# A change to a kernel

A Trainium2 kernel in raw Bass. Each change is traced through the code before it is run; then its result is given, and at the end why.

## The inputs

From the reference program:

~~~python
D_MODEL = 1024
BATCH = 1
SEQ = 1024
DEPTH = 1
CHUNK = 64
QUERY_BLOCK = 128
FOX_HEAD_DIM = 64
N_FOX_HEADS = (D_MODEL // 2) // FOX_HEAD_DIM
D_FOX = N_FOX_HEADS * FOX_HEAD_DIM
GDN_HEAD_DIM = 128
N_GDN_HEADS = (D_MODEL // 2) // GDN_HEAD_DIM
D_GDN = N_GDN_HEADS * GDN_HEAD_DIM
D_MIX = D_FOX + D_GDN
CONV_K = 4
D_FF = 4 * D_MODEL
EPS = 1e-6
PROJ_SIZES = (D_FOX, D_FOX, D_FOX, N_FOX_HEADS, D_GDN, D_GDN, D_GDN, N_GDN_HEADS, N_GDN_HEADS, D_GDN)
D_PROJ = sum(PROJ_SIZES)
kernel_name = "fox_gdn_hymba_sandwich_block"
_drawn_inputs = setup_inputs
def setup_inputs(seed: int = 0) -> dict:
    key = jax.random.key(seed)
    ks = jax.random.split(key, 16)
    f32 = jnp.float32
    def gain(k, n):
        return 1.0 + 0.1 * jax.random.normal(k, (n,), f32)
    x = jax.random.normal(ks[0], (BATCH, SEQ, D_MODEL), f32)
    pre_mix_norm = gain(ks[1], D_MODEL)
    w_in = jax.random.normal(ks[2], (D_MODEL, D_PROJ), f32) * D_MODEL ** -0.5
    fox_f_bias = 3.0 + 0.5 * jax.random.normal(ks[3], (N_FOX_HEADS,), f32)
    fox_out_norm = gain(ks[4], FOX_HEAD_DIM)
    gdn_conv_w = jax.random.normal(ks[5], (CONV_K, 3 * D_GDN), f32) * CONV_K ** -0.5
    gdn_a_log = jnp.log(jax.random.uniform(ks[6], (N_GDN_HEADS,), f32, 1.0, 16.0))
    dt = jnp.exp(jax.random.uniform(ks[7], (N_GDN_HEADS,), f32, np.log(1e-3), np.log(1e-1)))
    gdn_dt_bias = dt + jnp.log(-jnp.expm1(-dt))
    gdn_out_norm = gain(ks[8], GDN_HEAD_DIM)
    w_out = jax.random.normal(ks[9], (D_MIX, D_MODEL), f32) * D_MIX ** -0.5
    post_mix_norm = gain(ks[10], D_MODEL)
    pre_mlp_norm = gain(ks[11], D_MODEL)
    w_up = jax.random.normal(ks[12], (D_MODEL, D_FF), f32) * D_MODEL ** -0.5
    w_down = jax.random.normal(ks[13], (D_FF, D_MODEL), f32) * D_FF ** -0.5
    post_mlp_norm = gain(ks[14], D_MODEL)
    return {"x": x, "pre_mix_norm": pre_mix_norm, "w_in": w_in, "fox_f_bias": fox_f_bias,
            "fox_out_norm": fox_out_norm, "gdn_conv_w": gdn_conv_w, "gdn_a_log": gdn_a_log,
            "gdn_dt_bias": gdn_dt_bias, "gdn_out_norm": gdn_out_norm, "w_out": w_out,
            "post_mix_norm": post_mix_norm, "pre_mlp_norm": pre_mlp_norm, "w_up": w_up,
            "w_down": w_down, "post_mlp_norm": post_mlp_norm}
def setup_inputs(seed=0):
    import zlib
    import numpy as np
    out = dict(_drawn_inputs(seed))
    spreads = {}
    factors = {}
    for name, (base, spread) in spreads.items():
        noise = np.random.default_rng([zlib.crc32(name.encode()), seed]).standard_normal(out[name].shape)
        drawn = base * np.exp(spread * noise) if base else spread * noise
        out[name] = __import__('jax').numpy.asarray(drawn.astype(out[name].dtype))
    for name, factor in factors.items():
        out[name] = (out[name] * factor).astype(out[name].dtype)
    return out
~~~

## The kernel

This version passes the check below. Parts that the changes do not touch are left out, as marked.

~~~python
from contextlib import ExitStack
import concourse.bass as bass
from concourse import mybir
F32 = mybir.dt.float32
F32R = mybir.dt.float32r
BF16 = mybir.dt.bfloat16
ALU = mybir.AluOpType
ACT = mybir.ActivationFunctionType
AX_X = mybir.AxisListType.X
P = 128
SEQ = 1024
D = 1024
KT = D // P
NT = SEQ // P
HALF = SEQ // 2
D_FF = 4 * D
FT = D_FF // P
CHUNK = 64
NCHUNK = SEQ // CHUNK
FOX_HEADS, FOX_DIM = 8, 64
# ... lines 21 to 23 left out
TAPS = 4
EPS = 1e-6
# ... lines 26 to 36 left out
CQ, CK, CV, CZ = range(4)
ROW_CUM, ROW_BETA, ROW_G, ROW_REST = 0, 32, 64, 96
BETA, MINUS_G, G_EXP, G_REST = range(4)
# ... lines 40 to 55 left out
PREP_UNITS = [(0, 10), (0, 11), (0, 12), (0, 13), (1, 0), (1, 1), (1, 2), (1, 3)]
SCAN_UNITS = [4, 5, 6, 7, 8, 9]
# ... lines 58 to 64 left out
        for _ in range(count):
# ... lines 66 to 93 left out
def numbered(names):
    return {name: n + 1 for n, name in enumerate(names)}
FILLS = [s for s in PREP_FILLS if s[0] not in ("gl", "decay")]
FILL = numbered(FILLS)
# ... lines 98 to 111 left out
    elif _w in ACT_READS:
        _act.append(_s)
    elif _w in DVE_READS:
# ... lines 115 to 155 left out
def build(nc, x, pre_mix_norm, w_in, fox_f_bias, fox_out_norm, gdn_conv_w, gdn_a_log,
# ... lines 157 to 163 left out
    with ExitStack() as ctx:
        def sem(name):
            return ctx.enter_context(nc.semaphore(name))
# ... lines 167 to 169 left out
        def banks(first, count=1):
            return ps[:, first * 512:(first + count) * 512]
# ... lines 172 to 177 left out
        big_hi = big.enter_context(nc.sbuf_tensor("big_hi", [P, KT, SEQ], F32R, side="right"))
# ... lines 179 to 330 left out
        TAIL_HALF = NT + NT // 2
# ... lines 332 to 336 left out
        def bank(f):
# ... lines 338 to 345 left out
        def placed(name, at, shape, dt=F32):
            return nc.alloc_sbuf_tensor_at(name, shape, dt, offset=at)
        HT = NT // 2
        HK = KT // 2
        FP = FT // 2
        act_dram = nc.dram_tensor("act_dram", (8, FP, P, HALF), F32, kind="Internal").ap()
        xn_dram = nc.dram_tensor("xn_dram", (SEQ, D), F32, kind="Internal").ap()
# ... lines 353 to 359 left out
        x_t = [placed(f"x_t{s}", 118912 + 4096 * s, [P, D]) for s in range(2)]
        y_buf = [placed(f"y_buf{s}", 127104 + 4096 * s, [P, D]) for s in range(2)]
        post_mix_row = placed("post_mix_row", 135296, [P, D])
        pre_mlp_row = placed("pre_mlp_row", 139392, [P, D])
        halves = placed("halves", 143488, [P, 2])
# ... lines 365 to 370 stand in the diff
        bt_raw = {6: h_raw[:, 0:HK, :], 7: h_t3[:, :, :], 5: h_t1[:, :, :], 4: h_raw[:, HK:KT, :], 3: h_b22[:, :, :]}
        w_top = w_raw
# ... lines 373 to 381 left out
        c22 = [placed(f"c22_{s}", 94336 + 2048 * s, [P, HALF]) for s in range(2)]
        c21 = [placed(f"c21_{s}", 98432 + 2048 * s, [P, HALF]) for s in range(2)]
# ... lines 384 to 390 stand in the diff
        db_lo = [placed(f"db_lo{s}", at + 6144, [P, HALF], F32R) for s, at in enumerate(D_AT)]
        wd = {(0, 0): placed("wd11", 45184, [P, FP, HALF]), (1, 0): placed("wd21", 147424, [P, FP, HALF]),
# ... lines 393 to 401 stand in the diff
        late_loaded = sem("late_loaded")
        x_late_loaded = [sem(f"x_late_loaded{s}") for s in range(2)]
# ... lines 404 to 408 left out
        o_square = sem("o_square")
        o_mean = sem("o_mean")
        o_power = sem("o_power")
# ... lines 412 to 427 left out
        up_done = sem("up_done")
        p1_copied = sem("p1_copied")
        c11_relu = sem("c11_relu")
        c11_ready = sem("c11_ready")
        c_step = sem("c_step")
# ... lines 433 to 439 stand in the diff
        d_done = sem("d_done")
# ... lines 441 to 447 stand in the diff
        SLOT_LOADS = [loads_before(GDN_HEADS, KT - 2) + NT // 2, loads_before(GDN_HEADS, KT - 1) + NT // 2]
        W_OUT_SPLIT = gemm_block(GDN_HEADS, KT)
        def head_loop_over(eng):
            eng.wait_ge(stored, 32 + 32 * GDN_HEADS)
        def mixed_banks(t):
            return banks(6, 2) if t == 1 else fox_s
        def out_banks(t):
            return banks(2 * (t % 2), 2)
        NPRE = 3
        BEFORE = [(0, 1), (1, 1), (0, 2), (1, 2), (2, 1), (2, 2)]
        UP_ORDER = list(BEFORE)
        SPLIT_ORDER = list(BEFORE)
        def up_turns(f):
            return (6, 7, 5, 4, 3) if f < NPRE else (1, 6, 7, 5, 2, 4, 3)
        for f in range(FP):
            SPLIT_ORDER += [(f, i) for i in up_turns(f)]
            UP_ORDER += [(f, i) for i in ((1, 6, 2, 7, 5, 4, 3) if f == FP - 1 else up_turns(f))]
        UP, SPLIT = numbered(UP_ORDER), numbered(SPLIT_ORDER)
# ... lines 466 to 474 left out
        def splits_after(f, i):
            if f + 1 == FP:
                return ()
            count, target = SPLIT[(0, 3)], 0
            for g in range(f + 1):
                for j in up_turns(g):
                    count = max(count, target)
                    target = SPLIT[(g + 1, j)] if (g + 1, j) not in BEFORE else 0
                    if (g, j) == (f, i):
                        return SPLIT_ORDER[count:max(count, target)]
        S_ORDER = (5, 6, 7, 3)
# ... lines 486 to 494 left out
        def c_count(f, what):
            return 8 * f + C_ORDER.index(what) + 1
# ... lines 497 to 499 left out
        BT = numbered(BT_ORDER)
        BT_COLS = (slice(0, 3 * P), slice(3 * P, 4 * P))
        def up_weights(f, i):
# ... lines 503 to 510 left out
            return s_w[:, S_ORDER.index(i), :, :]
        def wait_up_weights(eng, f, i):
            if i in (1, 2):
                first = (f, i) in BEFORE
                eng.wait_ge(top_loaded[top_slot(f, first)], 16 * top_count(f, first))
            elif i == 4:
# ... lines 517 to 542 stand in the diff
            sp.dma_start(x_in[0][:, :], x[0:P, :]).then_inc(x_loaded[0], 16)
            sp.dma_start(pre_row[:, :], pre_mix_norm.rearrange("(a d) -> a d", a=1).to_broadcast([P, D])).then_inc(pre_row_loaded, 16)
# ... lines 545 to 673 left out
            def store_act(f, i):
# ... lines 675 to 677 left out
                elif i == 2:
                    sp.wait_ge(c_step, c_count(f, "c21r"))
                elif i == 1:
                    sp.wait_ge(c11_ready, f + 1)
                else:
                    tile = s_act[i]
                    sp.wait_ge(act_sums, 4 * f + (7, 5, 6, 3).index(i) + 1)
                sp.dma_start(act_dram[i, f, :, :], tile[:, :]).then_inc(act_stored[f % 2], 16)
# ... lines 686 to 690 left out
            def load_a(n):
                p, kf = divmod(n, FP)
                if n >= 4:
                    sp.wait_ge(d_lo_ready, 2 * (n - 4) + 2)
                if p == 0:
# ... lines 696 to 742 stand in the diff
        def _(act):
            def unit(u, jn):
# ... lines 745 to 747 left out
                src = gemm_ps[:, act_out]
                if b == NB - 1:
                    act.wait_ge(gemm_done, g * 2 + n + 1)
                    for hh in range(2):
                        hr = head_rows(hh)
                        nc.scalar.activation(k_split[hh][hr, act_out], src[hr, :], ACT.Copy).then_inc(k_hi_ready, 1)
# ... lines 754 to 756 left out
                if b in CONV_BLOCKS:
                    idx = 2 * CONV_BLOCKS.index(b) + n
# ... lines 759 to 765 left out
                else:
                    act.wait_ge(gemm_done, g * 2 + n + 1)
                    dst = {0: v_fox[:, act_out], 1: c_raw[:, CZ, act_out], 5: q_fox[:, act_out]}[b]
# ... lines 769 to 1050 left out
            for f in range(FP):
                for i in up_turns(f):
                    if i == 1:
                        p1_out(f)
                    elif i == 2:
                        c11_out(f)
# ... lines 1057 to 1063 stand in the diff
                    act.wait_ge(u_lo_ready, SPLIT[(FP - 1, 4)])
# ... lines 1065 to 1105 stand in the diff
                g = gemm_block(jn, b)
                dve.wait_ge(w_hi_ready, g + 1)
                dve.wait_ge(w_lo_ready, g)
                nc.vector.tensor_tensor(w_lo[slot_of(b)][:, :, :], w_raw[slot_of(b)][:, :, :], w_hi[slot_of(b)][:, :, :].bitcast(F32),
                                        ALU.subtract).then_inc(w_lo_ready, 1)
            def head_taps_copy(jn):
                src = conv_all[:, :].rearrange("p (t k h) -> p t k h", t=TAPS, k=3)[:, :, :, bass.ds(jn, 1)]
                nc.vector.tensor_copy(taps[:, :, :], src.rearrange("p t k h -> p t (k h)")).then_inc(head_taps, 1)
            def unit(u, jn, first_tap=0, last_tap=TAPS - 1):
                b, n = u // 2, u % 2
                if b == NB - 1:
                    cols = slice(n * HALF, (n + 1) * HALF)
                    for hh in range(2):
                        hr, other = head_rows(hh), head_rows(1 - hh)
                        dve.wait_ge(k_hi_ready, (jn * 4 + 2 * n) + hh + 1)
                        step = nc.vector.tensor_tensor(k_split[hh][other, cols], gemm_ps[hr, cols], k_split[hh][hr, cols].bitcast(F32), ALU.subtract)
# ... lines 1122 to 1127 left out
                dst = c_raw[:, kind, n * HALF:(n + 1) * HALF]
# ... lines 1129 to 1137 left out
            def x_lo_part(t):
                dve.wait_ge(x_hi, t + 1)
                cols = slice(t * P, (t + 1) * P)
# ... lines 1141 to 1343 left out
            def t3_part(t):
                cols = slice((t - HT) * P, (t - HT + 1) * P)
# ... lines 1346 to 1366 left out
            def up_lo(f, i):
                r = ring_of(f, i)
                dve.wait_ge(u_hi_ready, SPLIT[(f, i)])
                nc.vector.tensor_tensor(ring_lo[r][:, :, :], up_weights(f, i), ring_hi[r][:, :, :].bitcast(F32), ALU.subtract).then_inc(u_lo_ready, 1)
            def bt_lo_part(i, part):
                cols = BT_COLS[part]
                dve.wait_ge(bt_hi_ready, BT[(i, part)])
                nc.vector.tensor_tensor(bt_lo[i][:, :, cols], bt_raw[i][:, :, cols], bt_hi[i][:, :, cols].bitcast(F32), ALU.subtract).then_inc(bt_lo_ready, 1)
# ... lines 1375 to 1388 left out
            up_lo(0, 1)
            t1_part(NT - 2)
            out_mean(NT - 1, 0)
            up_lo(1, 1)
# ... lines 1393 to 1395 left out
            up_lo(0, 2)
            out_mean(NT - 1, 1)
            up_lo(1, 2)
# ... lines 1399 to 1414 stand in the diff
            def relu_square(f, what, tile):
                dve.wait_ge(c_step, c_count(f, what) - 1)
                nc.vector.scalar_tensor_tensor(out=tile[:, :], in0=tile[:, :], scalar=0.0, in1=tile[:, :], op0=ALU.max, op1=ALU.mult).then_inc(c_step, 1)
            def c_out(f, i):
                dve.wait_ge(up_done, UP[(f, i)])
                if i == 6:
                    dve.wait_ge(p1_copied, f + 1)
                    psum_add(f, "u2", "b", p1_buf[f % 3][:, :], u2_buf[:, :])
                elif i == 7:
                    dve.wait_ge(c_step, c_count(f, "u2"))
                    psum_add(f, "u3", "c", u2_buf[:, :], u3_buf[:, :])
                elif i == 5:
                    if f >= 2:
                        dve.wait_ge(act_sums, 4 * (f - 2) + 4)
                        dve.wait_ge(act_stored[f % 2], 112 * (f // 2))
                    dve.wait_ge(c_step, c_count(f, "u3"))
                    psum_add(f, "c22", "d", u3_buf[:, :], c22[f % 2][:, :])
                    relu_square(f, "c22r", c22[f % 2])
                elif i == 4:
                    psum_add(f, "c21", "c", u2_buf[:, :], c21[f % 2][:, :])
                    relu_square(f, "c21r", c21[f % 2])
# ... lines 1436 to 1500 stand in the diff
            nc.gpsimd.memset(row_bias[:, :], 0.0).then_inc(params_cleared, 1)
# ... lines 1502 to 1585 left out
            def power(n):
                col = (n // 2 + NT * (n % 2)) if n < 2 * NT else n
                pool.wait_ge(o_mean, n + 1)
                nc.gpsimd.tensor_tensor(o_rs[:, col:col + 1], o_ms[:, col:col + 1], halves[:, 0:1], ALU.pow).then_inc(o_power, 1)
            def t24_part(t):
                cols = slice((t - HT) * P, (t - HT + 1) * P)
# ... lines 1592 to 1596 left out
            def s_part(f, i):
                top, bot = w_top[f % 2], w_bot[f % 2]
                a11, a12, a21, a22 = top[:, 0:HK, :], top[:, HK:KT, :], bot[:, 0:HK, :], bot[:, HK:KT, :]
                dst = s_w[:, S_ORDER.index(i), :, :]
# ... lines 1601 to 1614 left out
            def act_sum_part(f):
# ... lines 1616 to 1623 left out
                nc.gpsimd.tensor_tensor(s_act[6][:, :], s_act[5][:, :], a11, ALU.subtract).then_inc(act_sums, 1)
                pool.wait_ge(act_sums, 4 * f + 3)
                nc.gpsimd.tensor_tensor(s_act[3][:, :], a12, s_act[6][:, :], ALU.subtract).then_inc(act_sums, 1)
            for t in range(NT):
                power(2 * t)
                if t > HT:
                    t24_part(t - 1)
                power(2 * t + 1)
# ... lines 1632 to 1639 left out
            for f in range(FP):
                if f + 2 < FP:
# ... lines 1642 to 1682 stand in the diff
                rhs_hi = big_hi[:, k, n * HALF:(n + 1) * HALF]
                rhs_lo = big_lo[:, k, n * HALF:(n + 1) * HALF]
                acc = banks(n)
                nc.tensor.matmul(acc, w_hi[s][:, k, :], rhs_hi, start=(k == 0), stop=False)
                nc.tensor.matmul(acc, w_hi[s][:, k, :], rhs_lo, start=False, stop=False)
                last = nc.tensor.matmul(acc, w_lo[s][:, k, :], rhs_hi, start=False, stop=(k == KT - 1))
                if k == KT - 1:
                    last.then_inc(gemm_done, 1)
# ... lines 1691 to 1708 left out
            for t in range(NT):
# ... lines 1710 to 1712 left out
                for k in range(KT):
                    last = nc.tensor.transpose(banks(2 + 2 * (t % 2), 2)[:, k * P:(k + 1) * P], x_n[t % 2][:, k * P:(k + 1) * P], ident)
# ... lines 1715 to 1726 left out
            for t in range(NT):
                last = nc.tensor.transpose(banks(2, 2)[:, t * P:(t + 1) * P], gate_rows[:, t * P:(t + 1) * P], ident)
# ... lines 1729 to 1732 left out
            def four_products(f, lhs, rhs):
                for i in range(4):
                    last = nc.tensor.matmul(bank(f)[:, i * P:(i + 1) * P], lhs(i), rhs(i), start=True, stop=True)
                last.then_inc(filled, 1)
            def four_turned(f, src):
                for i in range(4):
                    last = nc.tensor.transpose(bank(f)[:, i * P:(i + 1) * P], src(i), ident)
# ... lines 1740 to 1892 left out
            for t in range(NT):
# ... lines 1894 to 1898 left out
                for n in range(2):
                    acc = banks(2 * (t % 2) + n)
                    cols = slice(n * HALF, (n + 1) * HALF)
                    for k in range(KT):
                        nc.tensor.matmul(acc, m_hi[t % 2][:, k, :], big_hi[:, k, cols], start=(k == 0), stop=False)
                        nc.tensor.matmul(acc, m_hi[t % 2][:, k, :], big_lo[:, k, cols], start=False, stop=False)
                        last = nc.tensor.matmul(acc, m_lo[t % 2][:, k, :], big_hi[:, k, cols], start=False, stop=(k == KT - 1))
# ... lines 1906 to 1908 left out
            def up(f, i):
                first = i in (1, 6, 7, 5)
                r = ring_of(f, i)
                acc = {1: "a", 2: "a", 6: "b", 7: "c", 4: "c", 5: "d", 3: "d"}[i]
                acc = banks((0, 4, 5)[f]) if (f, i) in BEFORE else c_bank(f, acc)
# ... lines 1914 to 1938 left out
                elif i == 1:
                    pe.wait_ge(c11_relu, f - 1)
                elif i == 6:
                    pe.wait_ge(c_step, c_count(f - 2, "u2"))
                elif i == 7:
                    pe.wait_ge(c_step, c_count(f - 2, "c21"))
                else:
                    pe.wait_ge(c_step, c_count(f - 2, "c12"))
                if f == 0 and i in (4, 3):
                    pe.wait_ge(bt_lo_ready, BT[(i, 1)])
                for k in range(HK):
                    nc.tensor.matmul(acc, ring_hi[r][:, k, :], b_hi[:, k, :], start=(first and k == 0), stop=False, skip_group_check=True)
                    nc.tensor.matmul(acc, ring_hi[r][:, k, :], b_lo[:, k, :], start=False, stop=False, skip_group_check=True)
                    last = nc.tensor.matmul(acc, ring_lo[r][:, k, :], b_hi[:, k, :], start=False, stop=(k == HK - 1), skip_group_check=True)
                last.then_inc(up_done, 1)
# ... lines 1954 to 1956 left out
                up(f, i)
# ... lines 1958 to 1982 stand in the diff
                    if m == 0:
                        pe.wait_ge(d_lo_ready, 2 * n + 2)
                    last = d_product(n, m, False, n == NSTEP - 1)
                last.then_inc(d_tile_done, 1)
_INS = ['x', 'pre_mix_norm', 'w_in', 'fox_f_bias', 'fox_out_norm', 'gdn_conv_w', 'gdn_a_log', 'gdn_dt_bias', 'gdn_out_norm',
        'w_out', 'post_mix_norm', 'pre_mlp_norm', 'w_up', 'w_down', 'post_mlp_norm']
_OUTS = [((1, SEQ, D), 'float32')]
# ... lines 1990 to 2024 left out
~~~

## The check

Each version is built for the chip and then run in the instruction-level simulator with its race detector on. The run must end, and the outputs must be finite and agree with the reference within bounds. A version can fail by a data race, a semaphore race, a deadlock, NaN or inf, wrong values, a read of memory that it has not written, or a refusal by the build. The simulator fills memory that was never written with NaN and refuses most reads of bytes that still belong to an earlier tile.

## Change 1, to the kernel above

~~~diff
--- before.py
+++ after.py
@@ -365,6 +365,7 @@
         o_ss = placed("o_ss", 143520, [P, 3 * NT])
         o_ms = placed("o_ms", 143616, [P, 3 * NT])
         o_rs = placed("o_rs", 143712, [P, 3 * NT])
+        top_ss = placed("top_ss", 143808, [P, HT])
         BT_AT = {6: 147424, 7: 163808, 5: 180192, 4: 196576, 3: 212960}
         bt_hi = {i: placed(f"bt_hi{i}", at, [P, HK, HALF], F32R) for i, at in BT_AT.items()}
         bt_lo = {i: placed(f"bt_lo{i}", at + 8192, [P, HK, HALF], F32R) for i, at in BT_AT.items()}
@@ -384,7 +385,7 @@
         c12 = [placed(f"c12_{s}", 102528 + 2048 * s, [P, HALF]) for s in range(2)]
         s_act = {i: placed(f"s_act{i}", 106624 + 2048 * n, [P, HALF]) for n, i in enumerate((7, 5, 6, 3))}
         a_raw = [placed(f"a_raw{s}", 20608 + 2048 * s, [P, HALF]) for s in range(4)]
-        D_AT = (28800, 36992, 180192, 188384, 196576, 204768)
+        D_AT = (28800, 36992, 127104, 77952, 86144, 94336, 102528)
         da_hi = [placed(f"da_hi{s}", at, [P, HALF], F32R) for s, at in enumerate(D_AT)]
         da_lo = [placed(f"da_lo{s}", at + 2048, [P, HALF], F32R) for s, at in enumerate(D_AT)]
         db_hi = [placed(f"db_hi{s}", at + 4096, [P, HALF], F32R) for s, at in enumerate(D_AT)]
@@ -393,9 +394,7 @@
               (1, 1): placed("wd22", 180192, [P, FP, HALF]), (0, 1): placed("wd12", 77952, [P, FP, HALF])}
         c_bot = placed("c_bot", 110720, [P, HT, D])
         c_top = placed("c_top", 212960, [P, HT, D])
-        t_tmp = [placed(f"t_tmp{s}", 127104 + 2048 * s, [P, HALF]) for s in range(2)]
-        u_buf = placed("u_buf", 131200, [P, HT, HALF])
-        sq_buf = [placed(f"sq_buf{s}", 131200 + 4096 * s, [P, D]) for s in range(2)]
+        sq_buf = placed("sq_buf", 135296, [P, D])
         post_mlp_row = placed("post_mlp_row", 139392, [P, D])
         xn_top = placed("xn_top", 45184, [P, HT, D])
         xn_bot = placed("xn_bot", 61568, [P, HT, D])
@@ -433,7 +432,7 @@
         act_sums = sem("act_sums")
         act_stored = [sem(f"act_stored{s}") for s in range(2)]
         a_loaded = [sem(f"a_loaded{s}") for s in range(4)]
-        wd_loaded = [sem(f"wd_loaded{s}") for s in range(8)]
+        wd_loaded = [sem(f"wd_loaded{s}") for s in range(18)]
         t_ready = sem("t_ready")
         d_hi_ready = sem("d_hi_ready")
         d_lo_ready = sem("d_lo_ready")
@@ -441,7 +440,9 @@
         d_tile_done = sem("d_tile_done")
         evac_act = sem("evac_act")
         evac_dve = sem("evac_dve")
-        evac_pool = sem("evac_pool")
+        p1_tile_done = sem("p1_tile_done")
+        top_weighted = sem("top_weighted")
+        top_sum = sem("top_sum")
         final_step = sem("final_step")
         final_ready = sem("final_ready")
         out_stored = sem("out_stored")
@@ -517,26 +518,36 @@
                 eng.wait_ge(bot_loaded[f % 2], 16 * (f // 2 + 1))
             else:
                 eng.wait_ge(s_ready, s_count(f, i))
-        PASSES = (1, 2, 3, 7, 5, 6, 4)
+        PASSES = (1, 2, 6, 7, 5, 4, 3)
+        SET_OF = (0, 0, 1, 0, 1, 0, 1)
         NSTEP = len(PASSES) * FP
         LAST = 4
-        WD_ORDER = ((0, 0), (1, 0), (1, 1), (0, 1))
-        WD_AHEAD = 6
-        FINAL_Z = 3 * HT
-        FINAL_V = 5 * HT
+        NSLOT = 3
+        WD_GROUPS = [((0, 0), a, b) for a, b in ((0, 1), (1, 2), (2, 4), (4, 8), (8, 12), (12, 16))]
+        WD_GROUPS += [(q, a, a + 4) for a in range(0, FP, 4) for q in ((1, 0), (1, 1), (0, 1))]
+        WD_FIRST = 3
         def d_slot(n):
-            return n % 2 if n < NSTEP - LAST else 2 + n - (NSTEP - LAST)
+            return n % NSLOT if n < NSTEP - LAST else NSLOT + n - (NSTEP - LAST)
         def d_bank(p, m):
-            return banks(4 * (p % 2) + m)
+            return banks(4 * SET_OF[p] + m)
         def wd_wait(eng, quadrant, kf):
-            j = WD_ORDER.index(quadrant) * FP + kf
-            eng.wait_ge(wd_loaded[j % 8], 16 * (j // 8 + 1))
+            j = [q == quadrant and a <= kf < b for q, a, b in WD_GROUPS].index(True)
+            eng.wait_ge(wd_loaded[j], 16)
+        def t_count(i, kf):
+            return 3 * FP + kf + 1 if i == 5 else 3 * kf + {7: 1, 6: 2, 4: 3}[i]
         def d_moving(n):
             p, kf = divmod(n, FP)
-            quadrant = {1: (0, 0), 2: (1, 0), 3: (1, 1), 5: (0, 1), 6: (0, 1)}.get(PASSES[p])
-            return t_tmp[n % 2][:, :] if quadrant is None else wd[quadrant][:, kf, :]
-        def t_count(n):
-            return n - 3 * FP + 1
+            quadrant = {1: (0, 0), 2: (1, 0), 6: (0, 0), 7: (0, 1), 5: (0, 1), 4: (1, 0), 3: (1, 1)}[PASSES[p]]
+            return wd[quadrant][:, kf, :]
+        def wait_moving(eng, n):
+            p, kf = divmod(n, FP)
+            if PASSES[p] in (1, 2, 3):
+                wd_wait(eng, {1: (0, 0), 2: (1, 0), 3: (1, 1)}[PASSES[p]], kf)
+            else:
+                eng.wait_ge(t_ready, t_count(PASSES[p], kf))
+        E_P1, E_C11, E_U, E_V, E_BACK = (HT * n for n in range(5))
+        def final_tile(n):
+            return HT + n if n < HT else n - HT
         block = ctx.enter_context(nc.Block())
         @block.sync
         def _(sp):
@@ -696,47 +707,48 @@
                     sp.wait_ge(act_stored[kf % 2], 112 * (kf // 2 + 1))
                 sp.dma_start(a_raw[n % 4][:, :], act_dram[PASSES[p], kf, :, :]).then_inc(a_loaded[n % 4], 16)
             def load_wd(j):
-                quadrant, kf = WD_ORDER[j // FP], j % FP
-                if j == FP:
-                    sp.wait_ge(up_done, UP[(FP - 1, 7)])
-                elif j == 2 * FP:
-                    sp.wait_ge(up_done, UP[(FP - 1, 4)])
-                elif j == 3 * FP:
+                quadrant, a, b = WD_GROUPS[j]
+                if j == 6:
                     sp.wait_ge(up_done, len(UP_ORDER))
                     sp.wait_ge(c_step, 8 * FP)
+                    sp.wait_ge(act_sums, 4 * FP)
                     for s in range(2):
                         sp.wait_ge(act_stored[s], 112 * FP // 2)
                 r, c = quadrant
-                sp.dma_start(wd[quadrant][:, kf, :], w_down[(FP * r + kf) * P:(FP * r + kf + 1) * P, c * HALF:(c + 1) * HALF]).then_inc(wd_loaded[j % 8], 16)
+                sp.dma_start(wd[quadrant][:, a:b, :], w_down[(FP * r + a) * P:(FP * r + b) * P, c * HALF:(c + 1) * HALF]
+                             .rearrange("(k p) n -> p k n", p=P)).then_inc(wd_loaded[j], 16)
             sp.wait_ge(u_lo_ready, SPLIT[(FP - 1, 4)])
             sp.wait_ge(s_ready, 4 * FP)
             for n in range(4):
                 load_a(n)
             sp.wait_ge(up_done, UP[(FP - 1, 2)])
-            for j in range(WD_AHEAD):
+            for j in range(WD_FIRST):
                 load_wd(j)
             for i in (4, 2, 1):
                 store_act(FP - 1, i)
             for n in range(4, NSTEP):
-                load_a(n)
-                if n - 4 + WD_AHEAD < 4 * FP:
-                    load_wd(n - 4 + WD_AHEAD)
-                if n == 5:
+                if n == 6:
                     for i in (7, 5, 6, 3):
                         store_act(FP - 1, i)
+                load_a(n)
+                if n in (4, 5, 6):
+                    load_wd(WD_FIRST + n - 4)
+                elif n % 2 == 1 and 6 + (n - 7) // 2 < len(WD_GROUPS):
+                    load_wd(6 + (n - 7) // 2)
                 if n == FP:
                     sp.wait_ge(s_ready, 4 * FP)
                     sp.wait_ge(u_lo_ready, len(SPLIT_ORDER))
                     sp.dma_start(post_mlp_row[:, :], post_mlp_norm.rearrange("(a d) -> a d", a=1).to_broadcast([P, D])).then_inc(late_loaded, 16)
-                if n == 5 * FP + 4:
-                    sp.wait_ge(t_ready, 2 * FP)
+                if n == 5 * FP:
+                    sp.wait_ge(t_ready, 4 * FP)
                     for s in range(2):
                         sp.wait_ge(xn_stored[s], 16 * HT)
                     sp.dma_start(xn_top[:, :, :], xn_dram[0:HALF, :].rearrange("(t p) d -> p t d", p=P)).then_inc(late_loaded, 16)
                     sp.dma_start(xn_bot[:, :, :], xn_dram[HALF:SEQ, :].rearrange("(t p) d -> p t d", p=P)).then_inc(late_loaded, 16)
-            for t in range(NT):
+            for n in range(NT):
+                t = final_tile(n)
                 src = c_top[:, t, :] if t < HT else c_bot[:, t - HT, :]
-                sp.wait_ge(final_ready, t + 1)
+                sp.wait_ge(final_ready, n + 1)
                 sp.dma_start(out[t * P:(t + 1) * P, :], src).then_inc(out_stored, 16)
             sp.wait_ge(out_stored, 16 * NT)
         @block.scalar
@@ -1057,7 +1069,6 @@
                     for g, j in splits_after(f, i):
                         up_hi(g, j)
             def d_hi(n):
-                p, kf = divmod(n, FP)
                 s = d_slot(n)
                 act.wait_ge(a_loaded[n % 4], 16 * (n // 4 + 1))
                 if n == 0:
@@ -1065,41 +1076,76 @@
                     act.wait_ge(s_ready, 4 * FP)
                 elif n == 1:
                     act.wait_ge(up_done, UP[(FP - 1, 2)])
-                elif s < 2:
-                    act.wait_ge(d_done, n - 1)
+                elif n == 2:
+                    act.wait_ge(up_done, UP[(FP - 1, 7)])
+                    act.wait_ge(act_stored[0], 112 * FP // 2)
+                elif s < NSLOT:
+                    act.wait_ge(d_done, n - NSLOT + 1)
                 else:
-                    act.wait_ge(t_ready, t_count(6 * FP - 1))
+                    act.wait_ge(d_lo_ready, 2 * 5 * FP)
                 nc.scalar.activation(da_hi[s][:, :], a_raw[n % 4][:, :], ACT.Copy).then_inc(d_hi_ready, 1)
-                if p < 3:
-                    wd_wait(act, WD_ORDER[p], kf)
+                wait_moving(act, n)
+                nc.scalar.activation(db_hi[s][:, :], d_moving(n), ACT.Copy).then_inc(d_hi_ready, 1)
+            def p1_twice(m):
+                if m < HT - 1:
+                    act.wait_ge(p1_tile_done, m + 1)
                 else:
-                    act.wait_ge(t_ready, t_count(n))
-                nc.scalar.activation(db_hi[s][:, :], d_moving(n), ACT.Copy).then_inc(d_hi_ready, 1)
-            def d_evac(p, m):
-                dst = {0: u_buf[:, m, :], 2: c_top[:, m, HALF:D], 3: c_bot[:, m, 0:HALF]}.get(p)
-                if dst is not None:
-                    act.wait_ge(d_done, FP * (p + 1))
-                    nc.scalar.activation(dst, d_bank(p, m), ACT.Copy).then_inc(evac_act, 1)
-            def final_square(t):
-                src = c_top[:, t, :] if t < HT else c_bot[:, t - HT, :]
-                if t < HT:
-                    act.wait_ge(evac_dve, FINAL_V)
-                    act.wait_ge(evac_pool, 2 * HT)
-                else:
-                    act.wait_ge(evac_pool, 2 * HT)
-                    act.wait_ge(evac_dve, FINAL_V + (t - HT) + 1)
-                if t >= 2:
-                    act.wait_ge(o_square, 2 * NT + t - 1)
-                nc.scalar.activation(sq_buf[t % 2][:, :], src, ACT.Square, accum_out=o_ss[:, 2 * NT + t:2 * NT + t + 1]).then_inc(o_square, 1)
+                    act.wait_ge(d_done, FP)
+                if m == 0:
+                    act.wait_ge(c_step, 8 * FP)
+                nc.scalar.activation(banks(4 + m), banks(m), ACT.Copy).then_inc(evac_act, 1)
+            def c11_block(m):
+                act.wait_ge(d_done, 2 * FP)
+                nc.scalar.activation(c_top[:, m, 0:HALF], banks(m), ACT.Copy).then_inc(evac_act, 1)
+            def u_block(m):
+                act.wait_ge(d_done, 3 * FP)
+                for s in range(2):
+                    act.wait_ge(act_stored[s], 112 * FP // 2)
+                nc.scalar.activation(c_bot[:, m, HALF:D], banks(4 + m), ACT.Copy).then_inc(evac_act, 1)
+            def v_block(m):
+                act.wait_ge(d_done, 4 * FP)
+                nc.scalar.activation(c_bot[:, m, 0:HALF], banks(m), ACT.Copy).then_inc(evac_act, 1)
+            def u_back(m):
+                act.wait_ge(evac_act, E_V + m + 1)
+                nc.scalar.activation(banks(m), c_bot[:, m, HALF:D], ACT.Copy).then_inc(evac_act, 1)
+            def bottom_square(m):
+                act.wait_ge(evac_dve, HT + m + 1)
+                if m >= 1:
+                    act.wait_ge(o_square, 2 * NT + m)
+                nc.scalar.activation(sq_buf[:, :], c_bot[:, m, :], ACT.Square, accum_out=o_ss[:, 2 * NT + m:2 * NT + m + 1]).then_inc(o_square, 1)
+            def top_left_square(m):
+                act.wait_ge(top_sum, m)
+                if m == 0:
+                    act.wait_ge(o_square, 2 * NT + HT)
+                nc.scalar.activation(sq_buf[:, 0:HALF], c_top[:, m, 0:HALF], ACT.Square, accum_out=top_ss[:, m:m + 1]).then_inc(top_sum, 1)
+            def top_right_square(m):
+                n = 2 * NT + HT + m
+                act.wait_ge(d_tile_done, m + 1)
+                act.wait_ge(top_sum, HT)
+                if m >= 1:
+                    act.wait_ge(o_square, n)
+                nc.scalar.activation(sq_buf[:, 0:HALF], banks(4 + m), ACT.Square, accum_out=o_ss[:, n:n + 1]).then_inc(o_square, 1)
             for n in range(NSTEP):
                 d_hi(n)
                 p, k = divmod(n, FP)
-                if p >= 1 and 2 <= k < 2 + HT:
-                    d_evac(p - 1, k - 2)
-                if p == len(PASSES) - 1 and 6 <= k < 6 + HT:
-                    final_square(k - 6)
-            for t in range(HT, NT):
-                final_square(t)
+                if p == 1 and k == 1:
+                    for m in range(HT):
+                        p1_twice(m)
+                if 2 <= k < 2 + HT:
+                    if p == 2:
+                        c11_block(k - 2)
+                    elif p == 3:
+                        u_block(k - 2)
+                    elif p == 4:
+                        v_block(k - 2)
+                elif p == 4 and 6 <= k < 6 + HT:
+                    u_back(k - 6)
+                if p == 6 and 5 <= k < 5 + HT:
+                    bottom_square(k - 5)
+                elif p == 6 and 9 <= k < 9 + HT:
+                    top_left_square(k - 9)
+            for m in range(HT):
+                top_right_square(m)
         @block.vector
         def _(dve):
             def split_lo(jn, b):
@@ -1399,16 +1445,15 @@
             h2_norm(NT - 1)
             bt_lo_part(6, 0)
             bt_lo_part(7, 0)
-            bt_lo_part(5, 0)
             up_lo(2, 1)
             up_lo(2, 2)
+            bt_lo_part(5, 0)
             t1_part(NT - 1)
             t3_part(NT - 1)
             bt_lo_part(4, 0)
             bt_lo_part(3, 0)
             for i in (6, 7, 5, 4, 3):
                 bt_lo_part(i, 1)
-            for i in (6, 7, 5, 4, 3):
                 up_lo(0, i)
             def psum_add(f, what, bank, other, dst):
                 nc.vector.tensor_tensor(dst, c_bank(f, bank), other, ALU.add).then_inc(c_step, 1)
@@ -1436,65 +1481,79 @@
                 elif i == 3:
                     psum_add(f, "c12", "d", u2_buf[:, :], c12[f % 2][:, :])
                     relu_square(f, "c12r", c12[f % 2])
-            for f in range(FP):
-                for i in up_turns(f):
-                    if i > 2:
-                        c_out(f, i)
-                    for g, j in splits_after(f, i):
-                        up_lo(g, j)
             def d_lo(n):
                 s = d_slot(n)
                 dve.wait_ge(d_hi_ready, 2 * n + 1)
                 nc.vector.tensor_tensor(da_lo[s][:, :], a_raw[n % 4][:, :], da_hi[s][:, :].bitcast(F32), ALU.subtract).then_inc(d_lo_ready, 1)
                 dve.wait_ge(d_hi_ready, 2 * n + 2)
                 nc.vector.tensor_tensor(db_lo[s][:, :], d_moving(n), db_hi[s][:, :].bitcast(F32), ALU.subtract).then_inc(d_lo_ready, 1)
-            def d_evac(p, m):
-                bank = d_bank(p, m)
-                if p in (1, 4, 5):
-                    dve.wait_ge(d_done, FP * (p + 1))
-                if p == 1:
-                    dve.wait_ge(evac_act, m + 1)
-                    nc.vector.tensor_tensor(c_top[:, m, 0:HALF], bank, u_buf[:, m, :], ALU.add).then_inc(evac_dve, 1)
-                elif p == 4:
-                    dve.wait_ge(evac_act, 2 * HT + m + 1)
-                    nc.vector.tensor_tensor(c_top[:, m, HALF:D], bank, c_top[:, m, HALF:D], ALU.add).then_inc(evac_dve, 1)
-                    nc.vector.tensor_tensor(c_bot[:, m, HALF:D], bank, c_bot[:, m, 0:HALF], ALU.add).then_inc(evac_dve, 1)
-                elif p == 5:
-                    nc.vector.tensor_tensor(u_buf[:, m, :], bank, u_buf[:, m, :], ALU.add).then_inc(evac_dve, 1)
-                    dve.wait_ge(evac_dve, FINAL_Z + 2 * m + 1)
-                    nc.vector.tensor_tensor(c_top[:, m, HALF:D], c_top[:, m, HALF:D], u_buf[:, m, :], ALU.add).then_inc(evac_dve, 1)
-            def last_evac(m):
-                dve.wait_ge(d_tile_done, m + 1)
-                dve.wait_ge(evac_pool, 2 * HT)
-                nc.vector.tensor_tensor(c_bot[:, m, 0:HALF], c_bot[:, m, 0:HALF], d_bank(len(PASSES) - 1, m), ALU.subtract).then_inc(evac_dve, 1)
-            def final_mean(t):
-                dve.wait_ge(o_square, 2 * NT + t + 1)
-                nc.vector.tensor_scalar(o_ms[:, 2 * NT + t:2 * NT + t + 1], o_ss[:, 2 * NT + t:2 * NT + t + 1], 1.0 / D, EPS, ALU.mult, ALU.add).then_inc(o_mean, 1)
-            def finish(t):
-                y, xn = (c_top[:, t, :], xn_top[:, t, :]) if t < HT else (c_bot[:, t - HT, :], xn_bot[:, t - HT, :])
-                if t == 0:
+            for f in range(FP):
+                for i in up_turns(f):
+                    if (f, i) == (FP - 1, 3):
+                        d_lo(0)
+                    if i > 2:
+                        c_out(f, i)
+                    for g, j in splits_after(f, i):
+                        up_lo(g, j)
+            def c22_block(m):
+                dve.wait_ge(d_done, 5 * FP)
+                dve.wait_ge(evac_act, E_BACK + m + 1)
+                nc.vector.tensor_tensor(c_bot[:, m, HALF:D], banks(4 + m), c_bot[:, m, 0:HALF], ALU.add).then_inc(evac_dve, 1)
+            def c21_block(m):
+                dve.wait_ge(d_done, 6 * FP)
+                nc.vector.tensor_tensor(c_bot[:, m, 0:HALF], banks(m), c_bot[:, m, 0:HALF], ALU.add).then_inc(evac_dve, 1)
+            def bottom_mean(m):
+                n = 2 * NT + m
+                dve.wait_ge(o_square, n + 1)
+                nc.vector.tensor_scalar(o_ms[:, n:n + 1], o_ss[:, n:n + 1], 1.0 / D, EPS, ALU.mult, ALU.add).then_inc(o_mean, 1)
+            def bottom_finish(m):
+                n = 2 * NT + m
+                y = c_bot[:, m, :]
+                if m == 0:
                     dve.wait_ge(late_loaded, 80)
-                dve.wait_ge(o_power, 2 * NT + t + 1)
-                nc.vector.scalar_tensor_tensor(out=y, in0=y, scalar=o_rs[:, 2 * NT + t:2 * NT + t + 1], in1=post_mlp_row[:, :],
+                dve.wait_ge(o_power, n + 1)
+                nc.vector.scalar_tensor_tensor(out=y, in0=y, scalar=o_rs[:, n:n + 1], in1=post_mlp_row[:, :], op0=ALU.mult, op1=ALU.mult).then_inc(final_step, 1)
+                dve.wait_ge(final_step, m + 1)
+                nc.vector.tensor_tensor(y, y, xn_bot[:, m, :], ALU.add).then_inc(final_ready, 1)
+            def top_left_weighted(m):
+                dve.wait_ge(top_sum, m + 1)
+                nc.vector.tensor_scalar(top_ss[:, m:m + 1], top_ss[:, m:m + 1], D * EPS, None, ALU.add).then_inc(top_weighted, 1)
+                nc.vector.tensor_tensor(c_top[:, m, 0:HALF], c_top[:, m, 0:HALF], post_mlp_row[:, 0:HALF], ALU.mult).then_inc(top_weighted, 1)
+            def top_mean(m):
+                n = 2 * NT + HT + m
+                dve.wait_ge(o_square, n + 1)
+                dve.wait_ge(top_weighted, 2 * HT)
+                nc.vector.tensor_scalar(o_ms[:, n:n + 1], o_ss[:, n:n + 1], top_ss[:, m:m + 1], 1.0 / D, ALU.add, ALU.mult).then_inc(o_mean, 1)
+            def top_finish(m):
+                n = 2 * NT + HT + m
+                left, right = c_top[:, m, 0:HALF], c_top[:, m, HALF:D]
+                dve.wait_ge(o_power, n + 1)
+                nc.vector.scalar_tensor_tensor(out=right, in0=banks(4 + m), scalar=o_rs[:, n:n + 1], in1=post_mlp_row[:, HALF:D],
                                                op0=ALU.mult, op1=ALU.mult).then_inc(final_step, 1)
-                dve.wait_ge(final_step, t + 1)
-                nc.vector.tensor_tensor(y, y, xn, ALU.add).then_inc(final_ready, 1)
-            for n in range(NSTEP):
+                nc.vector.scalar_tensor_tensor(out=left, in0=left, scalar=o_rs[:, n:n + 1], in1=xn_top[:, m, 0:HALF],
+                                               op0=ALU.mult, op1=ALU.add).then_inc(final_step, 1)
+                dve.wait_ge(final_step, HT + 2 * m + 2)
+                nc.vector.tensor_tensor(right, right, xn_top[:, m, HALF:D], ALU.add).then_inc(final_ready, 1)
+            for n in range(1, NSTEP):
                 d_lo(n)
                 p, k = divmod(n, FP)
-                if p >= 1 and 2 <= k < 2 + HT:
-                    d_evac(p - 1, k - 2)
-                if p == len(PASSES) - 1:
+                if 2 <= k < 2 + HT:
+                    if p == 5:
+                        c22_block(k - 2)
+                    elif p == 6:
+                        c21_block(k - 2)
+                if p == 6:
+                    if 6 <= k < 6 + HT:
+                        bottom_mean(k - 6)
                     if 7 <= k < 7 + HT:
-                        final_mean(k - 7)
-                    if 8 <= k < 8 + HT:
-                        finish(k - 8)
-            last_evac(0)
-            for t in range(HT, NT):
-                if t + 1 < NT:
-                    last_evac(t + 1 - HT)
-                final_mean(t)
-                finish(t)
+                        bottom_finish(k - 7)
+                    if 10 <= k < 10 + HT:
+                        top_left_weighted(k - 10)
+            top_mean(0)
+            for m in range(HT):
+                if m + 1 < HT:
+                    top_mean(m + 1)
+                top_finish(m)
         @block.gpsimd
         def _(pool):
             nc.gpsimd.memset(w_raw[1][:, :, :], 0.0).then_inc(gate_w_cleared, 1)
@@ -1642,41 +1701,30 @@
                     for i in S_ORDER:
                         s_part(f + 2, i)
                 act_sum_part(f)
-            def t_part(n):
-                p, kf = divmod(n, FP)
-                i = PASSES[p]
+            def t_part(i, kf):
                 b11, b12, b21, b22 = (wd[q][:, kf, :] for q in ((0, 0), (0, 1), (1, 0), (1, 1)))
-                if i in (7, 4):
-                    pool.wait_ge(d_lo_ready, 2 * (n - 2) + 2)
                 if i == 7:
+                    wd_wait(pool, (1, 1), kf)
                     wd_wait(pool, (0, 1), kf)
-                    wd_wait(pool, (1, 1), kf)
-                    nc.gpsimd.tensor_tensor(t_tmp[n % 2][:, :], b22, b12, ALU.subtract).then_inc(t_ready, 1)
-                elif i == 5:
-                    wd_wait(pool, (0, 0), kf)
-                    nc.gpsimd.tensor_tensor(b12, b12, b11, ALU.subtract).then_inc(t_ready, 1)
+                    nc.gpsimd.tensor_tensor(b12, b22, b12, ALU.subtract).then_inc(t_ready, 1)
                 elif i == 6:
-                    pool.wait_ge(d_lo_ready, 2 * (n - FP) + 2)
-                    nc.gpsimd.tensor_tensor(b12, b22, b12, ALU.subtract).then_inc(t_ready, 1)
+                    pool.wait_ge(t_ready, t_count(7, kf))
+                    pool.wait_ge(d_lo_ready, 2 * kf + 2)
+                    nc.gpsimd.tensor_tensor(b11, b12, b11, ALU.add).then_inc(t_ready, 1)
+                elif i == 4:
+                    pool.wait_ge(t_ready, t_count(6, kf))
+                    pool.wait_ge(d_lo_ready, 2 * (FP + kf) + 2)
+                    nc.gpsimd.tensor_tensor(b21, b21, b11, ALU.subtract).then_inc(t_ready, 1)
                 else:
-                    wd_wait(pool, (1, 0), kf)
-                    pool.wait_ge(t_ready, t_count(n - FP))
-                    nc.gpsimd.tensor_tensor(t_tmp[n % 2][:, :], b12, b21, ALU.subtract).then_inc(t_ready, 1)
-            def u_part(m):
-                pool.wait_ge(evac_dve, FINAL_Z + 2 * m + 1)
-                pool.wait_ge(evac_act, 2 * HT + m + 1)
-                nc.gpsimd.tensor_tensor(c_bot[:, m, 0:HALF], c_bot[:, m, 0:HALF], u_buf[:, m, :], ALU.add).then_inc(evac_pool, 1)
-                nc.gpsimd.tensor_tensor(c_bot[:, m, HALF:D], c_bot[:, m, HALF:D], u_buf[:, m, :], ALU.add).then_inc(evac_pool, 1)
-            for n in range(3 * FP, NSTEP):
-                t_part(n)
-                p, k = divmod(n, FP)
-                if p == len(PASSES) - 1:
-                    if 2 <= k < 2 + HT:
-                        u_part(k - 2)
-                    if 8 <= k < 8 + HT:
-                        power(2 * NT + k - 8)
-            for t in range(HT, NT):
-                power(2 * NT + t)
+                    pool.wait_ge(d_lo_ready, 2 * (3 * FP + kf) + 2)
+                    nc.gpsimd.tensor_tensor(b12, b22, b11, ALU.subtract).then_inc(t_ready, 1)
+            for kf in range(FP):
+                for i in (7, 6, 4):
+                    t_part(i, kf)
+            for kf in range(FP):
+                t_part(5, kf)
+            for n in range(NT):
+                power(2 * NT + n)
         @block.tensor
         def _(pe):
             def unit_part(s, n, k):
@@ -1958,25 +2006,34 @@
             def d_product(n, m, start, stop):
                 s, acc = d_slot(n), d_bank(n // FP, m)
                 cols = slice(m * P, (m + 1) * P)
-                nc.tensor.matmul(acc, da_hi[s][:, cols], db_hi[s][:, :], start=start, stop=False)
-                nc.tensor.matmul(acc, da_hi[s][:, cols], db_lo[s][:, :], start=False, stop=False)
-                return nc.tensor.matmul(acc, da_lo[s][:, cols], db_hi[s][:, :], start=False, stop=stop)
+                nc.tensor.matmul(acc, da_hi[s][:, cols], db_hi[s][:, :], start=start, stop=False, skip_group_check=True)
+                nc.tensor.matmul(acc, da_hi[s][:, cols], db_lo[s][:, :], start=False, stop=False, skip_group_check=True)
+                return nc.tensor.matmul(acc, da_lo[s][:, cols], db_hi[s][:, :], start=False, stop=stop, skip_group_check=True)
+            def banks_ready(p, m):
+                if p == 0 and m == 0:
+                    pe.wait_ge(c_step, c_count(FP - 2, "c12"))
+                    pe.wait_ge(c11_relu, FP - 1)
+                elif p == 1:
+                    pe.wait_ge(evac_act, E_P1 + m + 1)
+                elif m > 0:
+                    return
+                elif p == 3:
+                    pe.wait_ge(evac_act, E_C11 + HT)
+                elif p == 4:
+                    pe.wait_ge(evac_act, E_U + HT)
+                elif p == 5:
+                    pe.wait_ge(evac_act, E_BACK + HT)
+                elif p == 6:
+                    pe.wait_ge(evac_dve, HT)
             for n in range(NSTEP - LAST):
                 p, kf = divmod(n, FP)
                 pe.wait_ge(d_lo_ready, 2 * n + 2)
-                if kf == 0:
-                    if p == 0:
-                        pe.wait_ge(c_step, c_count(FP - 2, "c12"))
-                        pe.wait_ge(c11_relu, FP - 1)
-                    elif p == 1:
-                        pe.wait_ge(c_step, c_count(FP - 1, "c12"))
-                        pe.wait_ge(c11_relu, FP)
-                    elif PASSES[p - 2] in (1, 3, 7):
-                        pe.wait_ge(evac_act, HT * (1 + (0, 2, 3).index(p - 2)))
-                    else:
-                        pe.wait_ge(evac_dve, {1: HT, 4: 3 * HT}[p - 2])
                 for m in range(HT):
-                    last = d_product(n, m, kf == 0, kf == FP - 1)
+                    if kf == 0:
+                        banks_ready(p, m)
+                    last = d_product(n, m, kf == 0 and p in (0, 3), kf == FP - 1)
+                    if n == FP - 1 and m < HT - 1:
+                        last.then_inc(p1_tile_done, 1)
                 last.then_inc(d_done, 1)
             for m in range(HT):
                 for n in range(NSTEP - LAST, NSTEP):
~~~

### Trace

1. Hunks in order.
 - `top_ss` is added at 143808. `D_AT` becomes seven slots of 8192 bytes, slot 2 at 127104 and slots 3 to 6 at 77952 to 110720.
 - `t_tmp` and `u_buf` go. `sq_buf` is now one [P, D] tile at 135296.
 - `wd_loaded` grows to 18. `evac_pool` goes; `p1_tile_done`, `top_weighted` and `top_sum` come.
 - `PASSES` is reordered, with `SET_OF`, `WD_GROUPS`, `t_count` and `E_*`.
 - SP: grouped weight loads, stores moved to n == 6, xn loads at n == 80, outputs bottom first.
 - ACT, DVE and Pool: new evacuation, norm tail and in-place T parts. DVE also reorders `bt_lo_part` and `up_lo`, and runs `d_lo(0)` before `c_out(15, 3)`.
 - PE: accumulation over several passes through `banks_ready`.

2. Algebra. Does each bank hold the Winograd sum it should?
 - Pass 0 puts P1 in banks 0-3 and pass 1 adds P2, giving C11. `p1_twice` copies P1 to banks 4-7; pass 2 adds P6, giving U2; pass 4 adds P5; pass 6 adds P3, giving C12.
 - Pass 3 starts afresh in 0-3 with P7. `v_block` saves it, `u_back` puts U2 there, and pass 5 adds product 4.
 - T parts: 7 makes b12 = b22 - b12 (T3); 6 makes b11 = T3 + b11 (T2); 4 makes b21 = b21 - T2, which is minus T4; 5 makes b12 = b22 - T2 (T1).
 - The negated T4 suits `banks(m)` + P7 = U2 - P4 + P7 = C21. C22 = (U2+P5) + P7. All signs agree.

3. Accumulation without start onto ACT-written data. The Trainium skill (PSUM page) states that a matmul without `first_mm` adds where the bit is set, and that ScalarE writes leave bits alone. Are all bits of banks 4-7 set before pass 2? The up products write full 512-column, 128-partition accumulators, for instance `start=(first and k == 0)` over `acc`. The `c_bank` definition is left out, but `BEFORE` and the waits on f = 14 and f = 15 fit alternating sets of four. Banks 0-3 before pass 5 hold the bits of pass 3. So both seeds are added to.

4. PSUM orders.
 - `p1_twice(m)` waits `p1_tile_done` 1, 2, 3 and `d_done` 16. PE at n = 16 waits `evac_act` m+1 per bank, so bank m is read before it is written. Having reached 4, PE may also enter pass 2 without another wait.
 - Write of banks 4-7 against the up readers: DVE's by `c_step` 128. The c11 read of f = 15: `d_hi(16)` waited `wd_loaded[6]`, whose load waits both `act_stored` at 896, which follows `c11_ready` 16.
 - Pass 3 waits 8 (C11 out), pass 4 waits 12 (U2 out), pass 5 waits 20 (U2 back). Pass 6 waits `evac_dve` 4. ACT increments come in that order: 4+4+4+4+4.
 - Every evacuation works in the set that PE is not writing. In the tail, ACT reads bank 4+m after `d_tile_done` m+1 while PE writes bank 5+m; DVE reads 4+m only after `o_power`, hence after ACT's square. No collision.

5. T parts against readers. kf = 0: `t_part(6)` waits `d_lo_ready` 2 before overwriting b11; DVE's increment follows ACT's `d_hi`. `t_part(4)` waits 2*16+2, so pass 1 has read b21. `t_part(5, 0)` waits 2*48+2, after pass 3 has read b12; its b11 operand is covered by the earlier wait `t_count(6, 15)` = 47. Readers wait 3kf+1, +2, +3 or 49+kf; one engine increments in order. Does Pool stall the passes? Pass 2 at kf needs T4 of kf-1, which needs step 16+kf-1, well before 32+kf. No cycle.

6. Weight loads. Groups 0-5 are (0,0), 6-17 the rest. SP issues 0-2 early, 3-5 at n = 4, 5, 6, and 6+(n-7)//2 at odd n; group 17 goes at n = 29. Step 16 needs group 6 from n = 7; step 28 needs group 15 from n = 25, where `load_a(25)` waits only step 21. Each semaphore gets one DMA of 16, so none is shared. Group 6 waits all up products, `c_step`, `act_sums` and `act_stored`, which covers c22, c21, c12 and s_act under wd12.

7. Is the end of the up phase a deadlock? `d_lo(0)` before `c_out(15, 3)` needs `d_hi(0)`: wd group 0, a_raw 0 and `u_lo_ready` SPLIT[(15, 4)], all reached by f = 14's splits. None needs `c_out(15, 3)`. `d_hi(2)` waits `act_stored[0]` = 896, even f only; the f = 14 stores stand in lines left out, yet `load_a(14)` needs the same count. The f = 15 stores at n = 6 wait Pool's sums, which need `c_out(15, 3)`, and that follows only `d_lo(0)`. Closed.

8. Memory.
 - Slots 3-6 lie in wd12; `d_hi(108)` waits `d_lo_ready` 160, so product 5 has finished with it. Slots 0-2 wait `d_done` n-2, right for a ring of three.
 - Slot 2 at 127104 is now written at n = 2 during the up phase. Its former tenant there is not fully printed (the ring and other buffers are left out); the waits on up (15, 7) and even stores look chosen for it. This stays the least visible place. `top_ss` ends at 143824, below 147424; other tenants of that gap are not printed.
 - `c_bot` from 110720 overlaps s_act; `u_block` waits both `act_stored`. xn covers wd11: `t_ready` 64 ends Pool's reads of T2, and `load_a(80)` has waited step 76, past pass 2.

9. Norm tail.
 - `o_square` runs 17..20 for the bottom, 21..24 for the top; `o_mean` and `power(16..23)` follow that order.
 - Bottom square m waits `evac_dve` 5+m. `sq_buf` reuse is serialised by `o_square`, then `top_sum`.
 - `top_mean`: (right sum + left sum + D*EPS)/D, the same mean plus EPS. Its scalar operands are legal for VectorE: a [P, 1] operand and an immediate. `top_left_weighted` follows `late_loaded` 80 waited in `bottom_finish(0)`.
 - `top_finish`: left weighted, times rs, plus xn; the wait 4+2m+2 covers both writes before `final_ready`. `final_tile` gives tiles 4-7 then 0-3, matching the increments.
 - Interleave: ACT k = 5 needs DVE k = 2; DVE k = 10 needs ACT k = 9. DVE has already issued the earlier `d_lo` steps, so nothing waits in a ring.

10. DVE reorder. `u_lo_ready` order stays (2,1), (2,2), then (0,6), (0,7), (0,5), (0,4), (0,3); `bt_lo_ready` order stays 6, 7, 5, 4, 3 for each part. Counts still match `SPLIT` and `BT`. ACT's own order is left out; nothing printed makes its hi halves wait on the delayed lows.

11. Each VectorE instruction has at most one PSUM input, and GpSimd touches none. No fault was found in the printed lines. The riskiest new access is `p1_twice` seeding banks 4-7, closed by `pe.wait_ge(evac_act, E_P1 + m + 1)` and bits already set; next is slot 2, resting on `d_hi(2)`'s waits. The forecast is a pass, with a data race over unseen tenants of slot 2 as the main alternative.

Verdict before the run: it passes the check (chance of passing: 81 in 100).

### Result

The version passed the check. It also gave the right result on a Trainium2 chip.

## Why change 1 passed

A near version failed with a semaphore race:

~~~text
SemaphoreRace: SP (I-760) increments semaphore 211:wd_loaded1 from 48 to 64 and is not ordered after Pool (I-6766)'s wait for it >= 48, which can be met by SP (I-740) (incremented it to 48) and also by this update: on hardware the wait may pass after either.
~~~

From that version to this one (the hunks that bear on the fault; 2 others are left out):

~~~diff
--- before.py
+++ after.py
@@ -433,5 +433,5 @@
         act_stored = [sem(f"act_stored{s}") for s in range(2)]
         a_loaded = [sem(f"a_loaded{s}") for s in range(4)]
-        wd_loaded = [sem(f"wd_loaded{s}") for s in range(8)]
+        wd_loaded = [sem(f"wd_loaded{s}") for s in range(18)]
         t_ready = sem("t_ready")
         d_hi_ready = sem("d_hi_ready")
@@ -524,7 +524,7 @@
         LAST = 4
         NSLOT = 3
-        WD_ORDER = [((0, 0), kf) for kf in range(FP)] + [(q, kf) for kf in range(FP) for q in ((1, 0), (1, 1), (0, 1))]
-        WD = numbered(WD_ORDER)
-        WD_AHEAD = 6
+        WD_GROUPS = [((0, 0), a, b) for a, b in ((0, 1), (1, 2), (2, 4), (4, 8), (8, 12), (12, 16))]
+        WD_GROUPS += [(q, a, a + 4) for a in range(0, FP, 4) for q in ((1, 0), (1, 1), (0, 1))]
+        WD_FIRST = 3
         def d_slot(n):
             return n % NSLOT if n < NSTEP - LAST else NSLOT + n - (NSTEP - LAST)
@@ -532,6 +532,6 @@
             return banks(4 * SET_OF[p] + m)
         def wd_wait(eng, quadrant, kf):
-            j = WD[(quadrant, kf)] - 1
-            eng.wait_ge(wd_loaded[j % 8], 16 * (j // 8 + 1))
+            j = [q == quadrant and a <= kf < b for q, a, b in WD_GROUPS].index(True)
+            eng.wait_ge(wd_loaded[j], 16)
         def t_count(i, kf):
             return 3 * FP + kf + 1 if i == 5 else 3 * kf + {7: 1, 6: 2, 4: 3}[i]
@@ -716,5 +716,6 @@
                         sp.wait_ge(act_stored[s], 112 * FP // 2)
                 r, c = quadrant
-                sp.dma_start(wd[quadrant][:, kf, :], w_down[(FP * r + kf) * P:(FP * r + kf + 1) * P, c * HALF:(c + 1) * HALF]).then_inc(wd_loaded[j % 8], 16)
+                sp.dma_start(wd[quadrant][:, a:b, :], w_down[(FP * r + a) * P:(FP * r + b) * P, c * HALF:(c + 1) * HALF]
+                             .rearrange("(k p) n -> p k n", p=P)).then_inc(wd_loaded[j], 16)
             sp.wait_ge(u_lo_ready, SPLIT[(FP - 1, 4)])
             sp.wait_ge(s_ready, 4 * FP)
@@ -732,8 +732,8 @@
                         store_act(FP - 1, i)
                 load_a(n)
-                for _ in range(1 if n < 7 else 2):
-                    if ahead < 4 * FP:
-                        load_wd(ahead)
-                        ahead += 1
+                if n in (4, 5, 6):
+                    load_wd(WD_FIRST + n - 4)
+                elif n % 2 == 1 and 6 + (n - 7) // 2 < len(WD_GROUPS):
+                    load_wd(6 + (n - 7) // 2)
                 if n == FP:
                     sp.wait_ge(s_ready, 4 * FP)
~~~

The most exposed place is the weight-load count, and `.then_inc(wd_loaded[j], 16)` with `eng.wait_ge(wd_loaded[j], 16)` keeps it right. `WD_GROUPS` has 6 + 12 = 18 entries and there are 18 semaphores, so each receives one increment and every wait has one increment that can meet it.

The near version put 64 loads on 8 semaphores through `wd_loaded[j % 8]`. The message's `wd_loaded1` serves every eighth load: 1, 9, 17, 25 and so on. Its wait for 48 is load 17, which is (1, 1) at kf 0; on Pool that is `t_part(7, 0)`. SP issued load 25 at n = 15, where `load_a(15)` waits `d_lo_ready` 24 and, in pass 0, `act_stored[1]` 896. Nothing there shows that Pool has passed its wait or that load 17 has landed, so the increment from 48 to 64 could meet it too. The rule comes from the message.

The passing kernel before the change also had `wd_loaded[j % 8]`. There load j + 8 followed `load_a(j + 6)`, which waited for step j + 2. By then ACT had waited for load j in the first three passes, or had waited for the T part for which Pool did. Moving the T parts off the step count, with the new load order and two loads a step from n = 7, removed that protection. The trn2 chip run also gave the right result.

The trace in hindsight. The forecast was right. Step 6 decided it: "Each semaphore gets one DMA of 16, so none is shared" closes the risk that the near version met, though step 11 ranked two other places as riskier.

Step 4 is false in "Every evacuation works in the set that PE is not writing". `p1_twice(m)` for m = 0 to 2 reads bank m of set 0 while PE may write later banks of set 0; `p1_tile_done` and `evac_act` order it by bank.

Step 7 is false in "all reached by f = 14's splits": SP loads weight group 0 only after `sp.wait_ge(up_done, UP[(FP - 1, 2)])`, a product of f = 15. That product comes before (15, 3) in `UP_ORDER`, so the conclusion stands.

Steps 3, 7, 8 and 10 rested partly on left-out lines: `c_bank`, the f = 14 stores, slot 2's tenants and ACT's order. The simulator pass settles these for the checker, and the chip run shows a right result without settling each order.

To carry over. When loads share semaphores in rotation and a consumer is moved off the step that paced the loads, check for each reuse that the next increment is ordered after every engine's wait for the earlier count, or after the increments that the wait counted.
